# A change to a kernel

A Trainium2 kernel in raw Bass. Each change is traced through the code before it is run; then its result is given, and at the end why.

## The inputs

From the reference program:

~~~python
D_MODEL = 1024
BATCH = 1
SEQ = 512
DEPTH = 2
HEAD_DIM = 64
D_MIX = D_MODEL
N_META = 16
BLOCK = 128
PAD = BLOCK - N_META
ROPE_THETA = 500000.0
ROPE_DIM = HEAD_DIM // 4
NEG = -1e30
DSA_HEADS = 4
IDX_HEADS = 4
IDX_DIM = 64
TOPK_MAX = 256
FOX_HEADS = 4
GLA_HEADS = 4
GLA_DK = 64
GLA_DV = 128
GLA_RANK = 16
GLA_TAU = 16.0
GLA_CHUNK = 64
D_FF = ((8 * D_MODEL + 3 * 256 - 1) // (3 * 256)) * 256
IN_SPLITS = (
    DSA_HEADS * HEAD_DIM, HEAD_DIM, HEAD_DIM,
    IDX_HEADS * IDX_DIM, IDX_HEADS, IDX_DIM,
    FOX_HEADS * HEAD_DIM, FOX_HEADS * HEAD_DIM, FOX_HEADS * HEAD_DIM, FOX_HEADS,
    GLA_HEADS * GLA_DK, GLA_HEADS * GLA_DK, GLA_HEADS * GLA_DV, GLA_HEADS * GLA_DV, GLA_RANK,
)
N_IN = sum(IN_SPLITS)
kernel_name = 'hybrid_dsa_fox_gla_block'
_drawn_inputs = setup_inputs
def setup_inputs(seed: int = 0) -> dict:
    key = jax.random.key(seed)
    ks = jax.random.split(key, 16)
    f32 = jnp.float32
    def normal(k, shape, scale):
        return jax.random.normal(k, shape, f32) * scale
    def gain(k, shape):
        return 1.0 + 0.02 * jax.random.normal(k, shape, f32)
    return {
        'x': normal(ks[0], (BATCH, SEQ, D_MODEL), 1.0),
        'meta_tokens': normal(ks[1], (N_META, D_MODEL), 1.0),
        'attn_norm': gain(ks[2], (DEPTH, D_MODEL)),
        'w_in': normal(ks[3], (DEPTH, D_MODEL, N_IN), D_MODEL ** -0.5),
        'dsa_q_norm': gain(ks[4], (DEPTH, HEAD_DIM)),
        'dsa_k_norm': gain(ks[5], (DEPTH, HEAD_DIM)),
        'fox_q_norm': gain(ks[6], (DEPTH, HEAD_DIM)),
        'fox_k_norm': gain(ks[7], (DEPTH, HEAD_DIM)),
        'fox_f_bias': 2.0 + normal(ks[8], (DEPTH, FOX_HEADS), 0.1),
        'gla_gate_w2': normal(ks[9], (DEPTH, GLA_RANK, GLA_HEADS * GLA_DK), GLA_RANK ** -0.5),
        'gla_gate_b': normal(ks[10], (DEPTH, GLA_HEADS * GLA_DK), 0.1),
        'gla_out_norm': gain(ks[11], (DEPTH, GLA_DV)),
        'w_out': normal(ks[12], (DEPTH, D_MIX, D_MODEL), D_MIX ** -0.5),
        'ffn_norm': gain(ks[13], (DEPTH, D_MODEL)),
        'w_gate_up': normal(ks[14], (DEPTH, D_MODEL, 2 * D_FF), D_MODEL ** -0.5),
        'w_down': normal(ks[15], (DEPTH, D_FF, D_MODEL), D_FF ** -0.5),
    }
def setup_inputs(seed=0):
    import zlib
    import numpy as np
    out = dict(_drawn_inputs(seed))
    spreads = {}
    factors = {'dsa_q_norm': 8.0,
     'dsa_k_norm': 8.0,
     'fox_q_norm': 8.0,
     'fox_k_norm': 8.0,
     'gla_out_norm': 4.125}
    for name, (base, spread) in spreads.items():
        noise = np.random.default_rng([zlib.crc32(name.encode()), seed]).standard_normal(out[name].shape)
        drawn = base * np.exp(spread * noise) if base else spread * noise
        out[name] = jnp.asarray(drawn.astype(out[name].dtype))
    for name, factor in factors.items():
        out[name] = (out[name] * factor).astype(out[name].dtype)
    return out
~~~

## The kernel

This version passes the check below. Parts that the changes do not touch are left out, as marked.

~~~python
from contextlib import ExitStack
import numpy as np
import concourse.bass as bass
from concourse import mybir
F32 = mybir.dt.float32
F32R = mybir.dt.float32r
BF16 = mybir.dt.bfloat16
I32 = mybir.dt.int32
ALU = mybir.AluOpType
ACT = mybir.ActivationFunctionType
AX = mybir.AxisListType
DEPTH, D, SEQ, META = 2, 1024, 512, 16
# ... lines 13 to 15 left out
HALF = N // 2
NT = META + SEQ
CUT = NT // 2
QB = 128
NQ = 1 + SEQ // QB
KT = D // 128
FF = 2816
MF = FF // 128
# ... lines 24 to 28 left out
DKIK, IQ, SMALL, DQ, FQ, FK, FV, GQ, GK, GV, GG = 0, 1, 3, 4, 6, 8, 10, 12, 14, 16, 20
N_PROJ, N_OUT, N_GU, N_DN = 24, KT, 2, 3 * KT
UNITS = N_PROJ + N_OUT + N_GU + N_DN
U_OUT, U_GU, U_DN = N_PROJ, N_PROJ + N_OUT, N_PROJ + N_OUT + N_GU
STREAM = DEPTH * UNITS
DN_PARTS = (8, 8, 6)
GROUPS_7 = MF - 1
PAIRS = KT // 2
BLOCK = PAIRS * 128
# ... lines 38 to 45 stand in the diff
P_ATT, P_FFN, P_DQ, P_DK, P_FQ, P_FK, P_GO, P_GB, P_FB, P_W2 = 0, 8, 16, 17, 18, 19, 20, 21, 23, 24
P_NEXT = P_W2 + 256
N_PAR = P_NEXT + KT
C_ID, C_ONE, C_BLK, C_ROT, C_COS, C_SIN = 0, 128, 256, 384, 512, 512 + N
C_CAU = C_SIN + N
C_TRI = C_CAU + QB
# ... lines 52 to 148 left out
        width = width_of(job)
        before = {}
# ... lines 151 to 200 left out
def has_part(engine, step):
    if step[0] != "proj":
        return engine in ON[step[0]]
    _, k, hf, p = step
# ... lines 205 to 210 left out
ORDER, AUX, AUX_BEGUN = [], [], []
# ... lines 212 to 226 left out
TOKENS = [slice(0, NT)] * (DEPTH - 1) + [slice(META, META + SEQ)]
PARTS = [(slice(0, CUT), slice(CUT, NT))] * (DEPTH - 1) + [(slice(META, META + SEQ),)]
TOKEN_HALVES = [(slice(0, CUT), slice(CUT, NT))] * (DEPTH - 1) + [(slice(META, META + SEQ // 2), slice(META + SEQ // 2, META + SEQ))]
HALF_WIDTH = [CUT] * (DEPTH - 1) + [SEQ // 2]
class LayerSems:
    def __init__(self, sem, l):
# ... lines 233 to 237 left out
        self.rstd_ready = sem(f"rstd_ready_of{l}")
# ... lines 239 to 277 left out
        self.acc_free = sem(f"acc_free_of{l}")
        self.act_step = sem(f"act_step_of{l}")
        self.dve_step = sem(f"dve_step_of{l}")
class GroupSems:
    def __init__(self, sem):
        self.odd_scaled = sem("odd_scaled")
        self.forms_summed = sem("forms_summed")
        self.forms_hi = sem("forms_hi")
        self.forms_ready = sem("forms_ready")
        self.pv_summed = sem("pv_summed")
        self.rt_summed = sem("rt_summed")
        self.group_hi = sem("group_hi")
# ... lines 290 to 302 stand in the diff
    with ExitStack() as ctx:
        def sb(name, shape, dt=F32, scope=ctx):
            return scope.enter_context(nc.sbuf_tensor(name, shape, dt))
        def sem(name):
            return ctx.enter_context(nc.semaphore(name))
        h = sb("h", [128, KT, NT])
        xhi = sb("xhi", [128, KT, NT], F32R)
        xlo = sb("xlo", [128, KT, NT], F32R)
        with ExitStack() as even_groups:
            hi_b = sb("hi_b", [128, 7, BLOCK], F32R, even_groups)
            with ExitStack() as before_low:
                sums_b = sb("sums_b", [128, 4, BLOCK], F32, before_low)
            sums_lo_b = sb("sums_lo_b", [128, 4, BLOCK], F32R, even_groups)
        raw = sb("raw", [128, 2, KT, 128])
        whi = sb("whi", [128, 2, KT, 128], F32R)
        wlo = sb("wlo", [128, 2, KT, 128], F32R)
# ... lines 319 to 321 left out
        with ExitStack() as joined_parts:
            sb("before_joined", [128, C_COS], F32, joined_parts)
            u_part = sb("u_part", [128, CUT], F32, joined_parts)
            w_part = sb("w_part", [128, CUT], F32, joined_parts)
            s1 = sb("s1", [128, 2, CUT], F32, joined_parts)
# ... lines 327 to 339 left out
        rstd = sb("rstd", [128, NT])
        with ExitStack() as gate_and_up:
            sg = sb("sg", [128, NT], F32, gate_and_up)
            up = sb("up", [128, NT], F32, gate_and_up)
# ... lines 344 to 378 left out
        with ExitStack() as ffn:
            with ExitStack() as before_split:
                hid = sb("hid", [128, MF, NT], F32, before_split)
# ... lines 382 to 385 left out
            with ExitStack() as form_sums:
                sb("before_sums", [128, 4, BLOCK], F32, form_sums)
                sb("beside_odd_x", [128, NT], F32, form_sums)
                form_sum = sb("form_sum", [128, 4, CUT], F32, form_sums)
            with ExitStack() as odd_groups:
                raw4 = sb("raw4", [128, 2, 4, BLOCK], F32, odd_groups)
# ... lines 392 to 396 left out
                s0 = sb("s0", [128, CUT], F32, odd_groups)
# ... lines 398 to 409 left out
        hi_done = sem("hi_done")
        split_done = sem("split_done")
        half_done = sem("half_done")
# ... lines 413 to 418 left out
        sv = GroupSems(sem)
        def cols(base, n, rows=slice(0, 128)):
            return cst[rows, base:base + n]
        def bank(b, n, rows=slice(0, 128)):
            return ps[rows, b * 512:b * 512 + n]
        def keys_at(b, n):
            return b * 512 + (512 - n // 2 if n > 512 else 0)
        def two_banks(b, n=HALF):
            return ps[:, b * 512:(b + 2) * 512].rearrange("p (a c) -> p a c", a=2)[:, :, 0:n]
        def halves(ap):
            return ap.rearrange("p (a c) -> p a c", a=2)
        def wide(l, b):
            return two_banks(b, CUT) if len(PARTS[l]) == 2 else bank(b, SEQ)
        def tokens(l, ap):
            return halves(ap) if len(PARTS[l]) == 2 else ap[:, TOKENS[l]]
# ... lines 434 to 462 left out
        def group_slot(n):
            if n % 2:
                return raw4[:, 0], hi_a, sums_a, sums_lo_a, lo_raw_a
            return raw4[:, 1], hi_b, sums_b, sums_lo_b, lo_raw_b
        def group_banks(n):
            v = 4 * (n % 2)
            return {"v": v, "x": v + 1, "y": v + 2, "z": v + 3}
# ... lines 470 to 474 left out
        def _(sp):
# ... lines 476 to 492 left out
            for l in range(DEPTH):
                ev, g0 = layer[l], l * GROUPS_7
# ... lines 495 to 509 left out
                def spread(n):
                    sp.wait_ge(ev.roped, n + 1)
                    for k in ROPED[n]:
                        for hh in range(2):
                            row = group_rows(k)[1] + 16 * hh
                            sp.dma_start(feat[ROPE_ROWS[hh], place(k)], xnb[row:row + 16, 0]).then_inc(ev.spread[n], 16)
                do = dict(proj=proj, gather=gather, spread=spread)
                for step in ORDER[l][DMAE]:
                    do[step[0]](*step[1:])
                def load_group(n):
                    if n == 1:
                        sp.wait_ge(ev.acc_free, 2 + 1)
                    elif n == 2:
                        sp.wait_ge(sv.forms_ready, (l + 1) * PAIRS)
                    else:
                        sp.wait_ge(sv.group_lo, 3 * (g0 + n - 3) + 1)
                    sp.dma_start(group_slot(n)[0].rearrange("p b n -> p (b n)"),
                                 groups[l * GROUPS_7 + n - 1]).then_inc(sv.group_loaded[n % 2], 16)
                for n in range(N_PROJ + 4, U_DN):
                    load_unit(l * UNITS + n, n % 2)
                    if n == U_OUT + 4:
                        load_group(1)
                for n in range(2, GROUPS_7 + 1):
                    load_group(n)
                sp.wait_ge(sv.product_done, len(PRODUCTS) * (g0 + GROUPS_7 - 1))
                for n in range(U_DN, UNITS + (4 if l < DEPTH - 1 else 0)):
                    load_unit(l * UNITS + n, n % 2)
                    if l < DEPTH - 1 and n == U_DN + 3:
                        sp.wait_ge(sv.hidden, (l + 1) * MF)
                        sp.dma_start(cst[:, C_COS:C_CAU], consts[:, C_COS:C_CAU]).then_inc(cst_loaded, 16)
# ... lines 540 to 549 left out
        def _(pool):
            pool.sem_inc(split_done, 2)
            def split_unit(n, b):
                pool.wait_ge(hi_done, n + 1)
                nc.gpsimd.tensor_tensor(wlo[:, b], raw[:, b], whi[:, b].bitcast(F32),
                                        ALU.subtract).then_inc(split_done, 1)
            for l in range(DEPTH):
                ev, g0 = layer[l], l * GROUPS_7
# ... lines 558 to 616 left out
                def clear_gla_odd():
                    pool.wait_ge(split_done, 2 + split[0])
                    pool.wait_ge(ev.even_q_ready, 1)
                    cleared(nc.gpsimd.memset(feat[0:64, pair(GQ)], 0.0))
                def square(k):
                    pool.wait_ge(ev.sq_whole, SPLIT_SQUARES.index(k) + 1)
                    pool.wait_ge(ev.sq_ready, SQUARES[k] + 1)
                    nc.gpsimd.tensor_tensor(sq_parts[:, 0], sqb[:, 0], sq_parts[:, 1].bitcast(F32), ALU.subtract).then_inc(ev.sq_split, 1)
                do = dict(proj=proj, square_parts=square, masks=masks, clear_fox=clear_fox, spread_sums=spread_sums, clear_even=clear_even,
                          clear_gla_even=clear_gla_even, clear_gla_odd=clear_gla_odd)
                for b in range(2):
                    if l == 0:
# ... lines 629 to 635 stand in the diff
                        pool.wait_ge(half_done, l * (2 * UNITS) + 4 + 2 * (U_GU + 2))
                    elif n > 2:
                        pool.wait_ge(sv.product_done, len(PRODUCTS) * (g0 + n - 2))
# ... lines 639 to 650 stand in the diff
        def _(pe):
            pe.sem_inc(half_done, 4)
            for l in range(DEPTH):
                ev, par, g0 = layer[l], par_all[:, l], l * GROUPS_7
                ident, ones = cols(C_ID, 128), cols(C_ONE, 128)
                def job_begin(job):
                    p, _, before = AUX[l][job]
# ... lines 658 to 819 left out
                def index(i, hd):
                    b0, done = job_begin(("index", i, hd))
                    pe.wait_ge(ev.key_split, 2)
                    pe.wait_ge(ev.query_split, hd + 1)
                    n = keys_to(i)
                    split_products(slice(0, QB), keys_at(b0, n), n, split_q(hd)[:, tokens_of(i)], 1).then_inc(done, 1)
# ... lines 826 to 957 left out
                do = dict(prenorm=prenorm, proj=proj, norm=norm, rope=rope, turn_tile=turn_tile, turn_k=turn_k, gate=gate,
                          index=index, logits=logits, turn=turn, values=values, meta_turn=meta_turn,
# ... lines 960 to 970 left out
                for ks in (range(KT - 1), (KT - 1,)):
                    for n in range(2):
                        pe.wait_ge(ev.acc_free, N_OUT + n + 1)
                        pe.wait_ge(hi_done, l * UNITS + (U_GU + n + 1))
# ... lines 975 to 978 left out
                for n in range(2):
                    pe.wait_ge(split_done, l * UNITS + (U_GU + n + 3))
                    for hf in range(len(parts)):
                        low_pass(n, n, 2 * n + hf, parts[hf], x_tiles, range(KT), True).then_inc(half_done, 2 // len(parts))
                    if n == 0:
                        prenorm(1)
                for q in range(RING):
# ... lines 986 to 992 stand in the diff
                    return lambda i: (xhi[:, 2 * i + 1, cut], xlo[:, 2 * i + 1, cut])
                def form(f):
                    return lambda i: (fhi[:, i, f, 0:width], flo[:, i, f, 0:width])
                def product(bank_no, high, low, x, begins):
                    for i in range(PAIRS):
                        of = slice(i * 128, (i + 1) * 128)
                        for t in range(2):
                            nc.tensor.matmul(bank(bank_no, width), high[:, of], x(i)[t], start=(begins and i == 0 and t == 0),
                                             stop=False, skip_group_check=True)
                    return [(low[:, i * 128:(i + 1) * 128], x(i)[0]) for i in range(PAIRS)]
                def low_products(bank_no, pairs):
# ... lines 1004 to 1039 stand in the diff
                for s, kts in enumerate(DN_PARTS):
                    k0 = sum(DN_PARTS[:s])
                    for b in range(2):
                        for hf in range(len(parts)):
                            unit_part(b, U_DN + 2 * s + b, 2 * b + hf, hf, parts, hidden_tiles, order=range(k0, k0 + kts),
                                      first=(s == 0), last=(s == 2),
                                      waits={k: [(sv.hid_ready, l * MF + k + 1)] for k in range(k0, k0 + kts)} if hf == 0 and b == 0 else {})
                with pe.Fori(1, KT // 2) as j:
                    for b in range(2):
                        pe.wait_ge(ev.acc_free, j * 2 + (ACC_FFN + b - 1))
                        for s, kts in enumerate(DN_PARTS):
# ... lines 1051 to 1055 left out
        def _(act):
# ... lines 1057 to 1079 left out
            for l in range(DEPTH):
                ev, par, g0 = layer[l], par_all[:, l], l * GROUPS_7
                half0 = l * (2 * UNITS) + 4
                raw0 = l * (8 * UNITS)
                own = [0]
                def round_unit(n, slot):
                    act.wait_ge(half_done, n * 2 + (half0 - 2))
                    act.wait_ge(raw_loaded[slot], (n - slot) * 8 + (raw0 + 16))
                    round_slot(slot)
                def chain(ins):
                    own[0] += 1
                    ins.then_inc(ev.act_step, 1)
                    act.wait_ge(ev.act_step, own[0])
# ... lines 1093 to 1219 left out
                def index(i, hd):
                    b0, taken, _ = wait_done(("index", i, hd))
                    n = INDEX[(i, hd)]
                    if n >= 2:
                        act.wait_ge(ev.index_used, n - 1)
                    nk = keys_to(i)
                    at = keys_at(b0, nk)
                    nc.scalar.activation(relu[:, n % 2, 0:nk], ps[:, at:at + nk], ACT.Relu,
                                         scale=1.0 / 16).then_inc(taken, 1)
# ... lines 1229 to 1242 left out
                def turn(g, i, hd):
                    b0, taken, _ = wait_done(("turn", g, i, hd))
# ... lines 1245 to 1248 left out
                def meta_turn(g, i):
                    b0, taken, _ = wait_done(("meta_turn", g, i))
# ... lines 1251 to 1254 left out
                def gla_out(c):
                    b0, taken, _ = wait_done(("gla_out", c))
# ... lines 1257 to 1271 left out
                def mixed(g, i):
                    b0, _, _ = wait_done(("back", g, i))
# ... lines 1274 to 1282 left out
                do = dict(prenorm=prenorm, proj=proj, square=square, square_parts=square, norm=norm, split_k=split_k, split_q=split_q_hi, part=part, even_q=even_q,
                          turn_tile=turn_tile,
                          turn_k=turn_k, gate_split=gate_split, gate=gate, gate_log=gate_log, gate_exp=gate_exp, fox_log=fox_log,
                          index=index, logits=logits, turn=turn, meta_turn=meta_turn, mixed=mixed,
# ... lines 1287 to 1289 left out
                of = TOKENS[l]
                width = HALF_WIDTH[l]
                def forms_high(i):
                    act.wait_ge(sv.forms_summed, l * PAIRS + i + 1)
                    nc.scalar.activation(fhi[:, i, :, 0:width], form_sum[:, :, 0:width], ACT.Copy).then_inc(sv.forms_hi, 1)
                def raw_high(n):
                    raw_blocks, hi, _, _, _ = group_slot(n)
                    act.wait_ge(sv.group_loaded[n % 2], 16 * loads_before(l, n))
                    if n == 2:
                        act.wait_ge(half_done, half0 + 2 * (U_GU + 2))
# ... lines 1300 to 1315 stand in the diff
                        wait_done(("norm", GV + 3))
                    square_of(m, m % 2, of).then_inc(ev.sq_ready, 1)
                    if m % 2:
                        if m > 1:
                            act.wait_ge(sv.forms_summed, l * PAIRS + m // 2)
                        nc.scalar.activation(odd_x[:, of], h[:, m, of], ACT.Copy,
                                             scale=par[:, P_FFN + m:P_FFN + m + 1]).then_inc(sv.odd_scaled, 1)
                    elif m:
# ... lines 1324 to 1338 stand in the diff
                    nc.scalar.activation(sg[:, of], sg[:, of], ACT.Silu).then_inc(sv.sg_ready, 1)
# ... lines 1340 to 1370 stand in the diff
                        if l < DEPTH - 1 or U_DN + v < UNITS:
                            round_unit(U_DN + v, v % 2)
                    act.wait_ge(ev.acc_free, ACC_FFN + m + 1)
                    if l < DEPTH - 1:
                        x_high(m, par[:, P_NEXT + m:P_NEXT + m + 1])
                        act.wait_ge(h_done, l * KT + (KT + m - 1))
                        square_of(m, m % 2).then_inc(ev.sq_ready, 1)
                    if m == 1:
                        round_unit(U_DN + 7, 1)
        @block.vector
        def _(dve):
            def x_low(k, gain, n, of=slice(0, NT)):
# ... lines 1383 to 1394 left out
            for l in range(DEPTH):
                ev, par, g0 = layer[l], par_all[:, l], l * GROUPS_7
                half0 = l * (2 * UNITS) + 4
                own = [0]
                def chain(ins):
                    own[0] += 1
                    ins.then_inc(ev.dve_step, 1)
                    dve.wait_ge(ev.dve_step, own[0])
# ... lines 1403 to 1457 left out
                def gate_sum(t):
                    for c in range(NB):
                        of = feat[:, place(GG + 2 + t), block_of(c)]
# ... lines 1461 to 1498 left out
                def index(i, hd):
                    n = INDEX[(i, hd)]
                    nk = keys_to(i)
                    p, m = turn_of(l, ("index", i, hd))
                    dve.wait_ge(ev.job_taken[p], m)
                    if n == 0:
                        p, m = turn_of(l, ("turn_tile", SMALL))
                        dve.wait_ge(ev.job_taken[p], m)
                        dve.wait_ge(ev.masks_ready, MASKS)
                    if hd == 0 and i >= 3:
                        p, m = turn_of(l, ("logits", 0, i - 2, 3))
                        dve.wait_ge(ev.job_taken[p], m)
                    w = w_idx[:, i, hd:hd + 1]
                    sc = score[:, i % 2, 0:nk]
                    if hd == 0 and nk - TOPK > 16:
                        ins = nc.vector.scalar_tensor_tensor(sc, relu[:, n % 2, 0:nk], w, causal_to(nk), ALU.mult, ALU.add)
                    elif hd == 0:
                        ins = nc.vector.tensor_scalar(sc, relu[:, n % 2, 0:nk], w, None, ALU.mult)
                    else:
                        ins = nc.vector.scalar_tensor_tensor(sc, relu[:, n % 2, 0:nk], w, sc, ALU.mult, ALU.add)
                    ins.then_inc(ev.index_used, 1)
                    dve.wait_ge(ev.index_used, n + 1)
                    if hd == 3 and nk - TOPK <= 16:
                        chain(nc.vector.scalar_tensor_tensor(sc, sc, -1.0, causal_to(nk), ALU.mult, ALU.subtract))
# ... lines 1523 to 1583 left out
                def mixed(g, i):
                    dve.wait_ge(ev.mixed_hi, GROUPS[l][(g, i)] + 1)
                    b0, taken, _ = wait_done(("back", g, i))
# ... lines 1587 to 1590 left out
                def gla_att(c):
                    b0, taken, _ = wait_done(("gla_att", c))
# ... lines 1593 to 1623 left out
                def gla_mix(hd):
                    dve.wait_ge(ev.silu_done, 4)
                    nc.vector.tensor_tensor(feat[:, place(GG + hd)], feat[:, place(GV + hd)], feat[:, place(GG + hd)], ALU.mult).then_inc(ev.gla_mixed, 1)
                def gla_lo(hd):
                    dve.wait_ge(ev.gla_mixed, hd + 1)
                    dve.wait_ge(ev.gla_hi, hd + 1)
                    nc.vector.tensor_tensor(mix_lo[:, 4 + hd], feat[:, place(GG + hd)], mix_hi[:, 4 + hd].bitcast(F32),
                                            ALU.subtract).then_inc(ev.gla_split, 1)
                do = dict(proj=proj, norm=norm, rope=rope, split_k=split_k, split_q=split_q_lo, gate_split=gate_split, gate_log=gate_log, gate_sum=gate_sum, gate_arg=gate_arg,
                          fox_log=fox_log, decays=decays, index=index, topk=topk, lowest=lowest,
                          select=select, logits=logits, scale=scale, mixed=mixed, gla_att=gla_att, gla_kv=gla_kv,
                          silu=silu, gla_mix=gla_mix, gla_lo=gla_lo)
                for step in ORDER[l][DVEE]:
                    do[step[0]](*step[1:])
# ... lines 1638 to 1644 stand in the diff
                    if i:
# ... lines 1646 to 1651 stand in the diff
                def forms_low(i):
                    f = form_sum[:, :, 0:width]
# ... lines 1654 to 1659 stand in the diff
                    nc.vector.tensor_tensor(sums[:, SUM_R], sums[:, SUM_P], raw_blocks[:, RAW_B22], ALU.add).then_inc(sv.rt_summed, 1)
                    dve.wait_ge(sv.rt_summed, 2 * (g0 + n) - 1)
                    nc.vector.tensor_tensor(sums[:, SUM_T], sums[:, SUM_R], raw_blocks[:, RAW_B12], ALU.add).then_inc(sv.rt_summed, 1)
                def raw_low(n):
                    raw_blocks, hi, _, _, lo_raw = group_slot(n)
                    dve.wait_ge(sv.group_hi, 3 * (g0 + n) - 2)
                    nc.vector.tensor_tensor(lo_raw[:], raw_blocks[:, RAW_B11:RAW_B12 + 1], hi[:, 0:3].bitcast(F32),
                                            ALU.subtract).then_inc(sv.group_lo, 1)
                def sums_low(n, a, hi_count):
                    _, hi, sums, sums_lo, _ = group_slot(n)
                    dve.wait_ge(sv.group_hi, 3 * g0 + hi_count)
                    nc.vector.tensor_tensor(sums_lo[:, a:a + 2], sums[:, a:a + 2], hi[:, 3 + a:5 + a].bitcast(F32),
                                            ALU.subtract).then_inc(sv.group_lo, 1)
                chain(nc.vector.memset(rstd[:], 0.0))
# ... lines 1674 to 1754 stand in the diff
                for m in range(KT):
                    dve.wait_ge(half_done, half0 + 2 * (U_DN + (m + 5 if m < 2 else 3 * (m + 1))))
                    scaled = (sg, up)[m % 2]
                    if l == DEPTH - 1 and m == KT - 1:
                        for a in (0, SEQ // 2):
                            of = slice(META + a, META + a + SEQ // 2)
                            chain(nc.vector.tensor_tensor(scaled[:, of], wide(l, 2 * (m % 2))[:, a:a + SEQ // 2], rstd[:, of], ALU.mult))
                            nc.vector.tensor_tensor(h[:, m, of], scaled[:, of], h[:, m, of], ALU.add).then_inc(ev.acc_free, 1)
                        continue
                    chain(nc.vector.tensor_tensor(tokens(l, scaled[:]), wide(l, 2 * (m % 2)), tokens(l, rstd[:]), ALU.mult))
                    nc.vector.tensor_tensor(h[:, m, of], scaled[:, of], h[:, m, of], ALU.add).then_inc(ev.acc_free, 1)
# ... lines 1766 to 1780 left out
    at = {n: slice(edges[i], edges[i + 1]) for i, n in enumerate(names)}
# ... lines 1782 to 1868 left out
~~~

## The check

Each version is built for the chip and then run in the instruction-level simulator with its race detector on. The run must end, and the outputs must be finite and agree with the reference within bounds. A version can fail by a data race, a semaphore race, a deadlock, NaN or inf, wrong values, a read of memory that it has not written, or a refusal by the build. The simulator fills memory that was never written with NaN and refuses most reads of bytes that still belong to an earlier tile.

## Change 1, to the kernel above

~~~diff
--- before.py
+++ after.py
@@ -38,8 +38,10 @@
 RAW_B21, RAW_B11, RAW_B22, RAW_B12 = range(4)
 SUM_P, SUM_V, SUM_R, SUM_T = range(4)
 FORM_F1, FORM_F4, FORM_F5, FORM_F3 = range(4)
-PRODUCTS = ("a22_b22", "f1_v", "a21_b12", "f5_r", "f3_b11", "a11_t", "f4_p")
-DONE = {name: n + 1 for n, name in enumerate(PRODUCTS)}
+PRODUCTS = ("a22_b22", "f1_v", "f5_r", "f3_b11", "a21_b12", "f4_p", "a11_t")
+FIRST_PRODUCTS = ("a22_b22", "a21_b12", "f1_v", "f5_r", "f3_b11", "f4_p", "a11_t")
+SNAPS = ("q0", "q1", "u", "w")
+SNAP = {name: n + 1 for n, name in enumerate(SNAPS)}
 ACC_FFN = 2 + N_OUT + 1
 EARLY_HID = 7
 ROW_DV, ROW_LR, ROW_FF, ROW_IW = 0, 64, 96, 100
@@ -290,13 +292,18 @@
         self.group_lo = sem("group_lo")
         self.product_done = sem("product_done")
         self.snapped = sem("snapped")
-        self.u_ready = sem("u_ready")
         self.sg_ready = sem("sg_ready")
         self.hhi_ready = sem("hhi_ready")
         self.hid_ready = sem("hid_ready")
         self.hidden = sem("hidden")
         self.gate_scaled = sem("gate_scaled")
         self.group_loaded = [sem(f"group_loaded{b}") for b in range(2)]
+def products_of(n):
+    return FIRST_PRODUCTS if n == 1 else PRODUCTS
+def done_at(l, n, product):
+    return len(PRODUCTS) * (l * GROUPS_7 + n - 1) + products_of(n).index(product) + 1
+def snapped_at(l, n, name):
+    return len(SNAPS) * (l * GROUPS_7 + n - 1) + SNAP[name]
 def loads_before(l, n):
     return l * ((GROUPS_7 + n % 2) // 2) + (n + 1) // 2
 def hybrid_block(nc, hT, weights, groups, params, consts, out):
@@ -629,7 +636,7 @@
                         split_unit(b, b)
                 for step in ORDER[l][POOLE]:
                     do[step[0]](*step[1:])
-                def pv_sums(n):
+                for n in range(2, GROUPS_7 + 1):
                     raw_blocks, _, sums, _, _ = group_slot(n)
                     pool.wait_ge(sv.group_loaded[n % 2], 16 * loads_before(l, n))
                     if n == 2:
@@ -639,12 +646,6 @@
                     b21 = raw_blocks[:, RAW_B21:RAW_B21 + 1].broadcast_to([128, 2, BLOCK])
                     nc.gpsimd.tensor_tensor(sums[:, SUM_P:SUM_V + 1], raw_blocks[:, RAW_B11:RAW_B22 + 1], b21,
                                             ALU.add).then_inc(sv.pv_summed, 1)
-                for n in range(N_PROJ + 2, U_DN):
-                    split_unit(l * UNITS + n, n % 2)
-                    if n == U_OUT + 5:
-                        pv_sums(1)
-                for n in range(2, GROUPS_7 + 1):
-                    pv_sums(n)
                 for n in range(U_DN, UNITS + (2 if l < DEPTH - 1 else 0)):
                     split_unit(l * UNITS + n, n % 2)
         @block.tensor
@@ -986,7 +987,6 @@
                     pe.wait_ge(ev.job_taken[q], AUX_BEGUN[l][q])
                 t1, t2 = TOKEN_HALVES[l]
                 width = HALF_WIDTH[l]
-                pe.wait_ge(sv.forms_ready, (l + 1) * PAIRS)
                 def even_x(cut):
                     return lambda i: (xhi[:, 2 * i, cut], xlo[:, 2 * i, cut])
                 def odd_tiles(cut):
@@ -1004,36 +1004,46 @@
                     for n, (low, x) in enumerate(pairs):
                         ins = nc.tensor.matmul(bank(bank_no, width), low, x, start=False, stop=(n == PAIRS - 1), skip_group_check=True)
                     return ins
+                def first_product(n, hi, lo_raw, at, seen):
+                    pe.wait_ge(sv.group_hi, seen + 1)
+                    rest = product(at["y"], hi[:, 1], lo_raw[:, 1], odd_tiles(t2), True)
+                    pe.wait_ge(sv.group_lo, seen + 1)
+                    low_products(at["y"], rest).then_inc(sv.product_done, 1)
+                def product_of_f1(n, hi, sums_lo, at, seen):
+                    pe.wait_ge(sv.forms_ready, (l + 1) * PAIRS)
+                    pe.wait_ge(sv.group_hi, seen + 2)
+                    rest = product(at["z"], hi[:, 3 + SUM_V], sums_lo[:, SUM_V], form(FORM_F1), True)
+                    pe.wait_ge(sv.group_lo, seen + 2)
+                    low_products(at["z"], rest).then_inc(sv.product_done, 1)
+                def product_of_a21(n, hi, lo_raw, at):
+                    rest = product(at["x"], hi[:, 2], lo_raw[:, 2], even_x(t2), True)
+                    low_products(at["x"], rest).then_inc(sv.product_done, 1)
                 for n in range(1, GROUPS_7 + 1):
                     _, hi, _, sums_lo, lo_raw = group_slot(n)
                     at, seen = group_banks(n), 3 * (g0 + n - 1)
                     if n == 2:
                         pe.wait_ge(ev.acc_free, ACC_FFN)
                     elif n > 2:
-                        pe.wait_ge(sv.gate_scaled, l * MF + n - 1)
-                    pe.wait_ge(sv.group_hi, seen + 1)
-                    rest = product(at["x"], hi[:, 1], lo_raw[:, 1], odd_tiles(t2), True)
-                    pe.wait_ge(sv.group_lo, seen + 1)
-                    low_products(at["x"], rest).then_inc(sv.product_done, 1)
-                    pe.wait_ge(sv.group_hi, seen + 2)
-                    rest = product(at["z"], hi[:, 3 + SUM_V], sums_lo[:, SUM_V], form(FORM_F1), True)
-                    pe.wait_ge(sv.group_lo, seen + 2)
-                    low_products(at["z"], rest).then_inc(sv.product_done, 1)
-                    pe.wait_ge(sv.snapped, 2 * (g0 + n) - 1)
-                    rest = product(at["x"], hi[:, 2], lo_raw[:, 2], even_x(t2), False)
-                    low_products(at["x"], rest).then_inc(sv.product_done, 1)
+                        pe.wait_ge(sv.hidden, l * MF + n - 1)
+                    first_product(n, hi, lo_raw, at, seen)
+                    if n == 1:
+                        product_of_a21(n, hi, lo_raw, at)
+                    product_of_f1(n, hi, sums_lo, at, seen)
                     pe.wait_ge(sv.group_hi, seen + 3)
-                    rest = product(at["y"], hi[:, 3 + SUM_R], sums_lo[:, SUM_R], form(FORM_F5), True)
+                    pe.wait_ge(sv.snapped, snapped_at(l, n, "q0"))
+                    rest = product(at["y"], hi[:, 3 + SUM_R], sums_lo[:, SUM_R], form(FORM_F5), False)
                     pe.wait_ge(sv.group_lo, seen + 3)
                     low_products(at["y"], rest).then_inc(sv.product_done, 1)
-                    pe.wait_ge(sv.snapped, 2 * (g0 + n))
+                    pe.wait_ge(sv.snapped, snapped_at(l, n, "q1"))
                     rest = product(at["z"], hi[:, 0], lo_raw[:, 0], form(FORM_F3), False)
                     low_products(at["z"], rest).then_inc(sv.product_done, 1)
+                    if n > 1:
+                        product_of_a21(n, hi, lo_raw, at)
+                    pe.wait_ge(sv.snapped, snapped_at(l, n, "u"))
+                    rest = product(at["y"], hi[:, 3 + SUM_P], sums_lo[:, SUM_P], form(FORM_F4), False)
+                    low_products(at["y"], rest).then_inc(sv.product_done, 1)
                     rest = product(at["v"], hi[:, 3 + SUM_T], sums_lo[:, SUM_T], even_x(t1), True)
                     low_products(at["v"], rest).then_inc(sv.product_done, 1)
-                    pe.wait_ge(sv.u_ready, g0 + n)
-                    rest = product(at["y"], hi[:, 3 + SUM_P], sums_lo[:, SUM_P], form(FORM_F4), False)
-                    low_products(at["y"], rest).then_inc(sv.product_done, 1)
                 def hidden_tiles(k):
                     return hhi[:, k], hlo[:, k]
                 pe.wait_ge(sv.gate_scaled, l * MF + GROUPS_7)
@@ -1300,16 +1310,21 @@
                     elif n > 2:
                         act.wait_ge(sv.product_done, len(PRODUCTS) * (g0 + n - 2))
                     nc.scalar.activation(hi[:, 0:3], raw_blocks[:, RAW_B11:RAW_B12 + 1], ACT.Copy).then_inc(sv.group_hi, 1)
-                def sums_high(n):
+                def pv_high(n):
                     _, hi, sums, _, _ = group_slot(n)
                     act.wait_ge(sv.pv_summed, g0 + n)
                     nc.scalar.activation(hi[:, 3:5], sums[:, SUM_P:SUM_V + 1], ACT.Copy).then_inc(sv.group_hi, 1)
+                def rt_high(n):
+                    _, hi, sums, _, _ = group_slot(n)
                     act.wait_ge(sv.rt_summed, 2 * (g0 + n))
                     nc.scalar.activation(hi[:, 5:7], sums[:, SUM_R:SUM_T + 1], ACT.Copy).then_inc(sv.group_hi, 1)
                 for m in range(KT):
-                    round_unit(U_OUT + m + 2, m % 2)
+                    if m < KT - 1:
+                        round_unit(U_OUT + m + 2, m % 2)
                     act.wait_ge(ev.acc_free, 2 + m + 1)
                     x_high(m, par[:, P_FFN + m:P_FFN + m + 1], of)
+                    if m == KT - 1:
+                        round_unit(U_OUT + m + 2, m % 2)
                     if m >= 2:
                         act.wait_ge(ev.summed, m - 1)
                     else:
@@ -1324,15 +1339,13 @@
                         forms_high(m // 2 - 1)
                     if m == 5:
                         raw_high(1)
-                    elif m == 6:
-                        sums_high(1)
                 act.wait_ge(ev.summed, KT)
                 nc.scalar.activation(sum_parts[:, 0, of], rstd[:, of], ACT.Copy).then_inc(ev.sum_hi, 1)
+                forms_high(PAIRS - 1)
                 prenorm(1)
-                forms_high(PAIRS - 1)
                 nc.scalar.preload_act_table_set("silu_and_others")
                 def snapshot(n, product, bank_name, to):
-                    act.wait_ge(sv.product_done, len(PRODUCTS) * (g0 + n - 1) + DONE[product])
+                    act.wait_ge(sv.product_done, done_at(l, n, product))
                     nc.scalar.activation(to, bank(group_banks(n)[bank_name], width), ACT.Copy).then_inc(sv.snapped, 1)
                 def silu_gate(n):
                     act.wait_ge(sv.gate_scaled, l * MF + n + 1)
@@ -1340,31 +1353,46 @@
                 def hidden_high(k):
                     act.wait_ge(sv.hidden, l * MF + k + 1)
                     nc.scalar.activation(hhi[:, k, of], hid[:, k, of], ACT.Copy).then_inc(sv.hhi_ready, 1)
+                pv_high(1)
+                rt_high(1)
                 for n in range(1, GROUPS_7 + 1):
-                    if n < GROUPS_7:
+                    if 1 < n < GROUPS_7:
                         raw_high(n + 1)
                     if n > 1:
                         act.wait_ge(sv.gate_scaled, l * MF + n)
-                    snapshot(n, "a22_b22", "x", s0[:, 0:width])
+                    snapshot(n, "a22_b22", "y", s0[:, 0:width])
                     silu_gate(n - 1)
                     if n > 2:
                         act.wait_ge(sv.hidden, l * MF + n - 1)
                     snapshot(n, "f1_v", "z", s1[:, n % 2, 0:width])
+                    if 1 < n < GROUPS_7:
+                        pv_high(n + 1)
+                    if n == GROUPS_7:
+                        act.wait_ge(sv.group_lo, 3 * (g0 + GROUPS_7 - 1) + 1)
+                        for k in range(2):
+                            hidden_high(k)
+                    snapshot(n, "f5_r", "y", u_part[:, 0:width])
+                    if n == 1:
+                        raw_high(2)
+                        pv_high(2)
                     if n < GROUPS_7:
-                        sums_high(n + 1)
-                act.wait_ge(sv.group_lo, 3 * (g0 + GROUPS_7 - 1) + 1)
-                for k in range(EARLY_HID):
+                        rt_high(n + 1)
+                    else:
+                        for k in range(2, EARLY_HID):
+                            hidden_high(k)
+                        round_unit(U_DN, 0)
+                    snapshot(n, "f4_p", "y", w_part[:, 0:width])
+                round_unit(U_DN + 1, 1)
+                act.wait_ge(sv.product_done, len(PRODUCTS) * (g0 + GROUPS_7))
+                for k in range(EARLY_HID, EARLY_HID + 3):
                     hidden_high(k)
-                for n in (U_DN, U_DN + 1):
-                    round_unit(n, n % 2)
                 silu_gate(GROUPS_7)
-                nc.scalar.preload_act_table_set("natural_log_exp_and_others")
-                act.wait_ge(sv.product_done, len(PRODUCTS) * (g0 + GROUPS_7))
-                for k in range(EARLY_HID, 2 * EARLY_HID):
+                for k in range(EARLY_HID + 3, 2 * EARLY_HID):
                     hidden_high(k)
                 round_unit(U_DN + 2, 0)
                 for k in range(2 * EARLY_HID, MF):
                     hidden_high(k)
+                nc.scalar.preload_act_table_set("natural_log_exp_and_others")
                 ahead = {0: (3, 4, 5), 1: (6,)}
                 for m in range(KT):
                     for v in ahead.get(m, (3 * m + 2, 3 * m + 3, 3 * m + 4)):
@@ -1638,7 +1666,7 @@
                 of = TOKENS[l]
                 t1, t2 = TOKEN_HALVES[l]
                 width = HALF_WIDTH[l]
-                def forms(i):
+                def forms_begin(i):
                     gain = par[:, P_FFN + 2 * i:P_FFN + 2 * i + 1]
                     f = form_sum[:, :, 0:width]
                     dve.wait_ge(sv.odd_scaled, l * PAIRS + i + 1)
@@ -1646,6 +1674,9 @@
                         dve.wait_ge(sv.forms_hi, l * PAIRS + i)
                     chain(nc.vector.scalar_tensor_tensor(f[:, FORM_F1], h[:, 2 * i, t1], gain, odd_x[:, t1], ALU.mult, ALU.subtract))
                     nc.vector.tensor_tensor(f[:, FORM_F4], odd_x[:, t1], odd_x[:, t2], ALU.add)
+                def forms_end(i):
+                    gain = par[:, P_FFN + 2 * i:P_FFN + 2 * i + 1]
+                    f = form_sum[:, :, 0:width]
                     chain(nc.vector.tensor_tensor(f[:, FORM_F5], f[:, FORM_F1], odd_x[:, t2], ALU.subtract))
                     nc.vector.scalar_tensor_tensor(f[:, FORM_F3], h[:, 2 * i, t2], gain, f[:, FORM_F5], ALU.mult,
                                                    ALU.add).then_inc(sv.forms_summed, 1)
@@ -1654,6 +1685,15 @@
                     dve.wait_ge(sv.forms_hi, l * PAIRS + i + 1)
                     nc.vector.tensor_tensor(flo[:, i, :, 0:width], f, fhi[:, i, :, 0:width].bitcast(F32),
                                             ALU.subtract).then_inc(sv.forms_ready, 1)
+                def split_unit(n, b):
+                    dve.wait_ge(hi_done, l * UNITS + n + 1)
+                    nc.vector.tensor_tensor(wlo[:, b], raw[:, b], whi[:, b].bitcast(F32), ALU.subtract).then_inc(split_done, 1)
+                def pv_sums(n):
+                    raw_blocks, _, sums, _, _ = group_slot(n)
+                    dve.wait_ge(sv.group_loaded[n % 2], 16 * loads_before(l, n))
+                    b21 = raw_blocks[:, RAW_B21:RAW_B21 + 1].broadcast_to([128, 2, BLOCK])
+                    nc.vector.tensor_tensor(sums[:, SUM_P:SUM_V + 1], raw_blocks[:, RAW_B11:RAW_B22 + 1], b21,
+                                            ALU.add).then_inc(sv.pv_summed, 1)
                 def rt_sums(n):
                     raw_blocks, _, sums, _, _ = group_slot(n)
                     dve.wait_ge(sv.pv_summed, g0 + n)
@@ -1674,81 +1714,97 @@
                 for m in range(KT):
                     dve.wait_ge(half_done, half0 + 2 * (U_OUT + m + 1))
                     nc.vector.tensor_tensor(tokens(l, h[:, m]), wide(l, 2 * (m % 2)), tokens(l, h[:, m]), ALU.add).then_inc(ev.acc_free, 1)
+                    if m and m % 2 == 0:
+                        forms_low(m // 2 - 1)
+                    elif m % 2 and m < KT - 1:
+                        split_unit(U_OUT + m + 2, m % 2)
                     dve.wait_ge(ev.acc_free, 2 + m + 1)
                     x_low(m, par[:, P_FFN + m:P_FFN + m + 1], l * (2 * KT) + (KT + m), of)
                     dve.wait_ge(ev.sq_ready, len(SQUARES) + m + 1)
                     if m:
                         dve.wait_ge(ev.summed, m)
                     nc.vector.tensor_tensor(rstd[:, of], rstd[:, of], sqb[:, m % 2, of], ALU.add).then_inc(ev.summed, 1)
-                    if m % 2 and m < KT - 1:
-                        forms(m // 2)
-                    elif m and m % 2 == 0:
-                        forms_low(m // 2 - 1)
-                    if m == 5:
-                        rt_sums(1)
-                    elif m == 6:
-                        raw_low(1)
+                    if m % 2 == 0:
+                        split_unit(U_OUT + m + 2, 0)
+                    elif m < KT - 1:
+                        forms_begin(m // 2)
+                        forms_end(m // 2)
+                split_unit(U_GU + 1, 1)
+                forms_begin(PAIRS - 1)
                 dve.wait_ge(ev.sum_hi, 1)
                 nc.vector.tensor_tensor(sum_parts[:, 1, of], rstd[:, of], sum_parts[:, 0, of].bitcast(F32), ALU.subtract).then_inc(ev.sum_split, 1)
-                forms(PAIRS - 1)
-                sums_low(1, SUM_P, 2)
+                forms_end(PAIRS - 1)
+                raw_low(1)
                 forms_low(PAIRS - 1)
-                sums_low(1, SUM_R, 3)
-                def u_sum(n):
-                    dve.wait_ge(sv.product_done, len(PRODUCTS) * (g0 + n - 1) + DONE["f5_r"])
-                    dve.wait_ge(sv.snapped, 2 * (g0 + n) - 1)
-                    nc.vector.tensor_tensor(u_part[:, 0:width], bank(group_banks(n)["y"], width), s0[:, 0:width], ALU.add).then_inc(sv.u_ready, 1)
+                def x_sum(n):
+                    x = bank(group_banks(n)["x"], width)
+                    dve.wait_ge(sv.product_done, done_at(l, n, "a21_b12"))
+                    dve.wait_ge(sv.snapped, snapped_at(l, n, "q0"))
+                    chain(nc.vector.tensor_tensor(x, x, s0[:, 0:width], ALU.add))
                 def up_second(n):
-                    dve.wait_ge(sv.product_done, len(PRODUCTS) * (g0 + n - 1) + DONE["f3_b11"])
-                    dve.wait_ge(sv.u_ready, g0 + n)
+                    dve.wait_ge(sv.product_done, done_at(l, n, "f3_b11"))
+                    dve.wait_ge(sv.snapped, snapped_at(l, n, "u"))
                     nc.vector.tensor_tensor(up[:, t2], bank(group_banks(n)["z"], width), u_part[:, 0:width], ALU.subtract)
-                def gates(n):
+                def gate_join(n):
                     at = group_banks(n)
-                    dve.wait_ge(sv.product_done, len(PRODUCTS) * (g0 + n - 1) + DONE["f4_p"])
-                    chain(nc.vector.tensor_tensor(w_part[:, 0:width], bank(at["y"], width), s0[:, 0:width], ALU.add))
+                    dve.wait_ge(sv.product_done, done_at(l, n, "a11_t"))
+                    dve.wait_ge(sv.snapped, snapped_at(l, n, "w"))
                     chain(nc.vector.tensor_tensor(bank(at["v"], width), bank(at["v"], width), w_part[:, 0:width], ALU.subtract))
-                    nc.vector.tensor_tensor(halves(sg[:, of]), two_banks(at["v"], width), halves(rstd[:, of]), ALU.mult).then_inc(sv.gate_scaled, 1)
+                def gate_scale(n):
+                    nc.vector.tensor_tensor(halves(sg[:, of]), two_banks(group_banks(n)["v"], width), halves(rstd[:, of]), ALU.mult).then_inc(sv.gate_scaled, 1)
                 def up_first(n):
-                    dve.wait_ge(sv.snapped, 2 * (g0 + n))
-                    chain(nc.vector.tensor_tensor(up[:, t1], w_part[:, 0:width], s1[:, n % 2, 0:width], ALU.subtract))
+                    chain(nc.vector.tensor_tensor(up[:, t1], bank(group_banks(n)["y"], width), s1[:, n % 2, 0:width], ALU.subtract))
                 def hidden(n):
                     dve.wait_ge(sv.sg_ready, l * MF + n + 1)
                     nc.vector.tensor_tensor(hid[:, n, of], up[:, of], sg[:, of], ALU.mult).then_inc(sv.hidden, 1)
                 def hidden_low(k):
                     dve.wait_ge(sv.hhi_ready, l * MF + k + 1)
                     nc.vector.tensor_tensor(hlo[:, k, of], hid[:, k, of], hhi[:, k, of].bitcast(F32), ALU.subtract).then_inc(sv.hid_ready, 1)
+                pv_sums(1)
+                rt_sums(1)
+                dve.wait_ge(ev.rstd_ready, 2)
+                dve.wait_ge(half_done, half0 + 2 * (U_GU + 1))
+                nc.vector.tensor_tensor(tokens(l, sg[:]), wide(l, 0), tokens(l, rstd[:]), ALU.mult).then_inc(sv.gate_scaled, 1)
+                sums_low(1, SUM_P, 2)
+                sums_low(1, SUM_R, 3)
+                dve.wait_ge(half_done, half0 + 2 * (U_GU + 2))
+                dve.wait_ge(sv.sg_ready, l * MF + 1)
+                nc.vector.tensor_tensor(tokens(l, hid[:, 0]), wide(l, 2), tokens(l, sg[:]), ALU.mult).then_inc(sv.hidden, 1)
+                dve.wait_ge(sv.hidden, l * MF + 1)
+                dve.sem_inc(ev.acc_free, 1)
                 for n in range(1, GROUPS_7 + 1):
-                    if n == 1:
-                        dve.wait_ge(ev.rstd_ready, 2)
-                        dve.wait_ge(half_done, half0 + 2 * (U_GU + 1))
-                        nc.vector.tensor_tensor(tokens(l, sg[:]), wide(l, 0), tokens(l, rstd[:]), ALU.mult).then_inc(sv.gate_scaled, 1)
-                        dve.wait_ge(half_done, half0 + 2 * (U_GU + 2))
-                        dve.wait_ge(sv.sg_ready, l * MF + 1)
-                        nc.vector.tensor_tensor(tokens(l, hid[:, 0]), wide(l, 2), tokens(l, sg[:]), ALU.mult).then_inc(sv.hidden, 1)
-                        dve.wait_ge(sv.hidden, l * MF + 1)
-                        dve.sem_inc(ev.acc_free, 1)
-                    else:
-                        gates(n - 1)
-                    if n < GROUPS_7:
+                    if n > 1:
+                        gate_join(n - 1)
+                        gate_scale(n - 1)
+                    if 1 < n < GROUPS_7:
                         rt_sums(n + 1)
                     if n > 1:
                         up_first(n - 1)
                         hidden(n - 1)
+                    if n == 1:
+                        x_sum(n)
                     if n < GROUPS_7:
+                        if n == 1:
+                            rt_sums(n + 1)
                         raw_low(n + 1)
                     else:
                         for k in range(EARLY_HID):
                             hidden_low(k)
-                    u_sum(n)
+                    up_second(n)
                     if n < GROUPS_7:
                         sums_low(n + 1, SUM_P, 3 * n + 2)
-                    up_second(n)
+                    if n > 1:
+                        x_sum(n)
                     if n < GROUPS_7:
                         sums_low(n + 1, SUM_R, 3 * n + 3)
-                gates(GROUPS_7)
+                gate_join(GROUPS_7)
+                hidden_low(EARLY_HID)
+                gate_scale(GROUPS_7)
+                for k in (EARLY_HID + 1, EARLY_HID + 2):
+                    hidden_low(k)
                 up_first(GROUPS_7)
                 hidden(GROUPS_7)
-                for k in range(EARLY_HID, MF):
+                for k in range(EARLY_HID + 3, MF):
                     hidden_low(k)
                 if l < DEPTH - 1:
                     chain(nc.vector.memset(rnb[:, 0], 0.0))
~~~

### Trace

1. Hunks in order.
 - Constants: `PRODUCTS` is reordered, `FIRST_PRODUCTS` is added for group 1, and `SNAPS` gives four snapshots per group. `u_ready` is removed. `done_at` and `snapped_at` are new.
 - Pool: the splits of units 26..33 and `pv_sums(1)` are removed. Pool keeps groups 2..21 and units from U_DN on.
 - PE: the first product goes to bank y, a21 has bank x alone, f4_p follows f5_r in y, and a11_t is last. The `hidden` wait replaces `gate_scaled`.
 - ACT: `sums_high` is divided into `pv_high`/`rt_high`; snapshots u and w are added; hidden_high and rounding move.
 - DVE m loop: takes the unit splits. `rt_sums(1)` and `raw_low(1)` leave it.
 - DVE tail: `raw_low(1)`, `forms_low(3)`, then `pv_sums(1)`, `rt_sums(1)`. `u_sum` is gone; `x_sum`, `gate_join`, `gate_scale` are new.

2. Unit splits on DVE: is each of 26..33 split once, in the right slot? U_OUT=24, U_GU=32, U_DN=34. m=0 gives 26 (slot 0), m=1 gives 27 (slot 1), m=2 gives 28, m=3 gives 29, m=6 gives 32, and the tail gives 33 (slot 1). That is eight units, as Pool did. ACT rounds unit 33 at m=7 after `x_high`, and DVE needs it only after the loop. Pool's next split, U_DN, waits for hi_done of unit 34, which ACT raises at group 21. Whether Pool's split of unit 25 is ordered before DVE's split of unit 26 depends on omitted ORDER lines, so nothing is concluded there.

3. m loop for deadlock. At m=2 `forms_low(0)` waits for forms_hi 1. ACT's `forms_high(0)` at m=2 needs acc_free for m=2 (raised just before) and forms_summed 1 (raised by `forms_end(0)` at m=1), so it advances. At m=7 ACT waits summed 6, already reached. In the tail, `forms_begin(3)` needs forms_hi 3 and odd_scaled 4, both given by ACT at m=6 and m=7. ACT's `forms_high(3)` needs `forms_end(3)`, which waits only for sum_hi, issued earlier. No cycle.

4. PE and snapshots, group 1: v=4, x=5, y=6, z=7. The y sequence is a22, q0 copied, f5 accumulated, u copied, f4 accumulated, w copied. Each accumulation waits on `snapped_at`. Bank x is read and rewritten by `x_sum` after a21 is done. Bank reuse by group 3 waits `hidden` = l*MF+2, which hidden(1) raises after up_first(1) and gate_scale(1) have read y, v and x. `x_sum` and `gate_join` each take one PSUM input and write fp32, which the Trainium skill's PSUM page allows VectorE.

5. Reuse of s0, u_part, w_part and s1: ACT's group-n snapshots wait gate_scaled l*MF+n, raised by gate_scale(n-1) after x_sum(n-1), up_second(n-1) and gate_join(n-1). s1[n%2] waits hidden(n-2). These are covered.

6. Moved reads of group 1's raw blocks. `raw4[:, 0]` is slot 1, shared by groups 1, 3, 5. Its readers for group 1 are `raw_high(1)`, `raw_low(1)`, `pv_sums(1)` and `rt_sums(1)` (RAW_B22, RAW_B12). What stops group 3's load? The SP line is `sp.wait_ge(sv.group_lo, 3 * (g0 + n - 3) + 1)`. For l=0, n=3 that is group_lo >= 1.
 - The first group_lo increment is `raw_low(1)`. In the old order rt_sums(1) ran at m=5, before raw_low(1) at m=6, and rt_sums(1) itself waited for Pool's pv_sums(1). So group_lo 1 meant every reader had finished.
 - In the new order DVE runs `raw_low(1)`, `forms_low(PAIRS - 1)`, `pv_sums(1)`, `rt_sums(1)`. Group_lo 1 arrives while both later readers are still ahead.

7. Does an earlier SP wait close it? Before load_group(3), SP does load_group(2), which waits `sv.forms_ready, (l + 1) * PAIRS` = 4, raised by forms_low(3). That too precedes pv_sums(1) in DVE order. `dma_start` does not hold SP until the data lands, so load_group(3) is issued straight after load_group(2). Group 3's DMA into `raw4[:, 0]` therefore starts with no order against pv_sums(1), which reads blocks B21, B11 and B22, or rt_sums(1), which reads B22 and B12. No wait by SP names pv_summed or rt_summed. It is a write-after-read race between the DMA and VectorE, on both layers. In layer 1 the value is 3*21+1=64, again raw_low(1) of that layer.

8. Later groups: for n=1, DVE runs rt_sums(2) before raw_low(2). For 1<n<21, rt_sums(n+1), which waits Pool's pv_summed, precedes raw_low(n+1). So load_group(n) for n >= 4 is protected. The gap belongs to group 1 alone.

9. pv_summed now has two writers. DVE raises it for group 1 and Pool for group 2. Pool's n=2 waits only group_loaded[0] (load after forms_ready) and half_done of U_GU+1, whose split and sum_split precede pv_sums(1). Hence the two increments have no order between them, and ACT's `pv_high(1)` wait for g0+1, as well as rt_sums(1)'s, could be met by Pool's. This is a second fault, a semaphore race; it matters later, since Pool must first see group 2's data land.

10. Hidden tiles at group 21: hidden_high(0), (1) keep the wait group_lo 3*(g0+20)+1, after rt_sums(21). hidden_high(7..9) now precede silu_gate(21) but follow product_done of all groups. The exact overlay with s0 sits in omitted lines and stays open.

11. Weighing: the rest of the schedule closes, but moving `raw_low(1)` ahead of pv_sums(1) and rt_sums(1) removed the order that `load_group(3)` relied on. That DMA is released just as DVE begins the reads, ahead of the group 2 landing needed for the pv_summed race. The missing order exists on every schedule. The forecast is a data race on `raw4[:, 0]`, with the semaphore race on pv_summed ranked second.

Verdict before the run: it fails with a data race (chance of passing: 5 in 100).

### Result

The version failed with a data race.

~~~text
RaceCondition: Single-core race (core 0)
WRITE(raw4) without proper synchronization with prior op READ(raw4) which is DVE instruction #441, but this WRITE is only synchronized with DVE instructions through #440. The current op is SDMA packets on HWDGE queue of SP (qSPDynamicHW) engines 0,1,2,3,4,5,6,7,8,9,10,11,12,13,14,15 (#64 on engine 0).
Prior Instruction I-14041 : DVE TensorTensor wait:S[group_loaded1]>=16 out=[dt.float32@sums_a_set:[[2048, 128], [1, 1024]]] in=[dt.float32@raw4_set+512:[[4096, 128], [1, 1024]], dt.float32@raw4_set:[[4096, 128], [0, 2], [1, 512]]] op=AluOpType.add  update:S[pv_summed]++1
Current Instruction I-165 :  SP DMACopy wait:S[group_lo]>=1 out=[dt.float32@raw4_set:[[4096, 128], [1, 2048]]] in=[dt.float32@in_groups_set+524288:[[2048, 128], [1, 2048]]] queue=qSPDynamicHW mode=Copy oob_is_err=True cce_op=AluOpType.bypass single_packet=False ant_dge_precooked=True  update:S[group_loaded1]+=16
~~~

## Trying a fix

Steps 6 and 7 found this fault. Likely I-14041, the #441 read, is `pv_sums(1)`; `I-165` is `load_group(3)` into `raw4[:, 0]`, and its `group_lo>=1` is the increment of `raw_low(1)`, #440. `raw_low(1)` belongs after both sums; step 9's `pv_summed` race needs an order, and the similar two-writer `split_done` may need one.

~~~diff
--- before.py
+++ after.py
@@ -642,4 +642,5 @@
                     if n == 2:
                         pool.wait_ge(half_done, l * (2 * UNITS) + 4 + 2 * (U_GU + 2))
+                        pool.wait_ge(sv.pv_summed, g0 + 1)
                     elif n > 2:
                         pool.wait_ge(sv.product_done, len(PRODUCTS) * (g0 + n - 2))
@@ -1688,4 +1689,5 @@
                 def split_unit(n, b):
                     dve.wait_ge(hi_done, l * UNITS + n + 1)
+                    dve.wait_ge(split_done, l * UNITS + n + 2)
                     nc.vector.tensor_tensor(wlo[:, b], raw[:, b], whi[:, b].bitcast(F32), ALU.subtract).then_inc(split_done, 1)
                 def pv_sums(n):
@@ -1735,5 +1737,4 @@
                 nc.vector.tensor_tensor(sum_parts[:, 1, of], rstd[:, of], sum_parts[:, 0, of].bitcast(F32), ALU.subtract).then_inc(ev.sum_split, 1)
                 forms_end(PAIRS - 1)
-                raw_low(1)
                 forms_low(PAIRS - 1)
                 def x_sum(n):
@@ -1763,4 +1764,5 @@
                 pv_sums(1)
                 rt_sums(1)
+                raw_low(1)
                 dve.wait_ge(ev.rstd_ready, 2)
                 dve.wait_ge(half_done, half0 + 2 * (U_GU + 1))
~~~

`group_lo` 1 now follows every VectorE read of group 1's blocks, as in later groups. Pool's group 2 increment follows `pv_sums(1)`, which waits for nothing from that Pool step. Each VectorE split follows the `n + 2` earlier counts, so unit 26 follows unit 25. The counts rest on Pool splitting units 24 and 25 in left-out `ORDER` steps, a small deadlock risk. Overlays of `s0`, `hhi` and `hlo` around group 21 are the larger remaining risk. Chance of passing: 77 in 100.

The patched version failed with a data race.

~~~text
RaceCondition: Single-core race (core 0)
WRITE(up) without proper synchronization with prior op READ(up) which is DVE instruction #460, but this WRITE is only synchronized with DVE instructions through #459.
Prior Instruction I-14097 : DVE TensorTensor wait:S[sg_ready]>=2 out=[dt.float32@hid_set+528:[[11616, 128], [1, 528]]] in=[dt.float32@up_set:[[528, 128], [1, 528]], dt.float32@sg_set:[[528, 128], [1, 528]]] op=AluOpType.mult  update:S[hidden]++1
Current Instruction I-14102 : DVE TensorTensor wait:S[snapped]>=7 out=[dt.float32@up_set+264:[[528, 128], [1, 264]]] in=[dt.float32@ps_set+1536:[[4096, 128], [1, 264]], dt.float32@u_part_set:[[264, 128], [1, 264]]] op=AluOpType.subtract 
~~~

### A second try, on top of the first

The `raw4` race is gone; a second fault that it hid shows. Here the later write is `I-14102`, `up_second(2)`, waiting for `snapped>=7`: 4 * 1 + 3, the u snapshot of group 2. It writes `up[:, t2]`. The read #460, I-14097, is `hidden(1)`, which multiplies `up` by `sg` into `hid_set+528`. Only `raw_low(3)`, without a wait for #460, stands between them, and VectorE's queue order alone is not accepted as completion. The snapshot orders the write only through #459. Formerly `up_second` waited for `u_ready`, raised by VectorE's own `u_sum(n)` after `hidden(n - 1)`; replacing it with the `snapped` wait lost that order. `hidden(n - 1)` raises `hidden` to `l * MF + n`, so that count supplies it. `gate_join`, `up_first` and `x_sum` keep `chain`, so their printed reuses are covered.

~~~diff
--- before.py
+++ after.py
@@ -1746,4 +1746,5 @@
                     dve.wait_ge(sv.product_done, done_at(l, n, "f3_b11"))
                     dve.wait_ge(sv.snapped, snapped_at(l, n, "u"))
+                    dve.wait_ge(sv.hidden, l * MF + n)
                     nc.vector.tensor_tensor(up[:, t2], bank(group_banks(n)["z"], width), u_part[:, 0:width], ALU.subtract)
                 def gate_join(n):
~~~

The wait names an increment that VectorE has always issued before `up_second(n)`: the preloop one for n = 1, then `hidden(n - 1)`, so it adds no cycle, and `up` is rewritten only after its reader finished. The other reuses of `sg`, `sums`, `u_part`, `w_part` and the banks pass through a chain or a counted wait. What remains is the overlays of `hhi` and `hlo` around group 21, whose offsets rest on left-out lines, and layer 1's counts. Chance of passing: 77 in 100.

The patched version passed the check.

The run confirms, in the simulator and not on a chip, that the patched version closes both reported races. The `pv_summed` and `split_done` waits were not tested alone; the latter's need rests on left-out `ORDER` lines, so it may be redundant. The patch gives up `raw_low(1)` before group 1's sums. "its `group_lo>=1` is the increment of `raw_low(1)`, #440" is wrong in its number: `forms_low(3)`, likely #440, stands between `raw_low(1)` and `pv_sums(1)`. "The snapshot orders the write only through #459" names the wrong source: by the printed order #459 is `up_first(1)`, whose own `chain` wait VectorE has passed. The u snapshot of group 2 itself reaches back only to `gate_scale(1)`, through the wait for `gate_scaled`.

## Why change 1 failed

A DMA's write needs synchronization with every prior VectorE read of the same bytes, by the first message's rule. In the passing kernel, `rt_sums(1)` ran at m=5, after waiting for Pool's `pv_sums(1)`, and `raw_low(1)` at m=6, so group_lo 1 implied that both other reads had finished.

The second message applies the same rule within one engine: issue order on VectorE does not show that an earlier read has completed. Before the change, the wait for `u_ready` supplied that completion for `up`.

A chip can be harmed by the first fault too (not run). The Trainium skill's DMA page says the SDMA engines do not wait on semaphores; only the issuing sequencer does. The DMA may therefore overwrite blocks still being read, depending on timing. No such harm is shown for the second fault: VectorE's queue is strict FIFO and `raw_low(3)` stands between the read and the write. On a chip the wait for `hidden` may only make explicit an order that already holds.

The trace in hindsight. The forecast was right. Step 11's "the rest of the schedule closes" goes too far: the first try's run reported the lost order on `up`, which no step found, and the wait for `hidden` in the patched version restores it. Steps 6 and 7 decided the case and hold: `raw_low(1)` supplies group_lo 1, and the forms_ready wait reaches only `forms_low(3)`. Layer 1's value recounts as 3*21+1=64.

Step 9's second fault, on pv_summed, was not reported but follows from the code. The patched version lacks it: Pool's group 2 sum now waits for `pv_summed` to reach `g0 + 1`, so its increment comes after the one that `pv_high(1)` and `rt_sums(1)` count. The sum_split remark in that step rests on left-out prenorm lines. Step 2 left open the order of the splits of units 25 and 26; the added `split_done` wait supplies it. Step 10 left the overlay with s0 open. The patched version's pass reports no fault there, though the lines that place it stay left out.

To carry over. When a change reorders a buffer's readers, moves one to another engine, or replaces a wait that stood before a write, check that the waits before the buffer's next write, by a DMA or by the same engine, together still cover every reader, not only the one that used to be last.
